# A change to a kernel

A Trainium2 kernel in Tile. Each change is traced through the code before it is run; then its result is given, and at the end why.

## The inputs

From the reference program:

~~~python
D_MODEL = 1024
BATCH = 1
SEQ = 256
DEPTH = 2
N_MIXERS = 2
N_SSD = (DEPTH + 1) // 2
N_FOX = DEPTH // 2
EPS = 1e-6
SSD_EXPAND = 2
SSD_D_INNER = SSD_EXPAND * D_MODEL
SSD_HEAD_DIM = 64
SSD_HEADS = SSD_D_INNER // SSD_HEAD_DIM
SSD_GROUPS = 4
SSD_HPG = SSD_HEADS // SSD_GROUPS
SSD_STATE = 128
SSD_CONV = 4
SSD_CHUNK = 128
SSD_CONV_DIM = SSD_D_INNER + 2 * SSD_GROUPS * SSD_STATE
SSD_IN_DIM = SSD_D_INNER + SSD_CONV_DIM + SSD_HEADS
FOX_HEAD_DIM = 64
FOX_HEADS = D_MODEL // FOX_HEAD_DIM
FOX_D = FOX_HEADS * FOX_HEAD_DIM
FOX_IN_DIM = 4 * FOX_D + FOX_HEADS
Q_BLOCK = 128
D_FF = 2816
FFN_CONV = 3
DEPTH_2 = 1
N_META = 16
BLOCK = 128
MLA_HEADS = 8
QK_NOPE = 64
QK_ROPE = 32
V_HEAD = 64
Q_LORA = 256
KV_LORA = 128
ROPE_THETA = 10000.0
MLA_WIDTH = MLA_HEADS * V_HEAD
CONV_CH = 512
CONV_K = 31
CONV_WIDTH = CONV_CH
MIX_WIDTH = MLA_WIDTH + CONV_WIDTH
IN_COLS = 2 * CONV_CH + Q_LORA + KV_LORA + QK_ROPE
N_KEYS = 128
N_EXPERTS = N_KEYS * N_KEYS
PEER_HEADS = 8
def setup_inputs(seed=0):
    out = dict(first_inputs(seed))
    for name, value in second_inputs(seed + 1).items():
        if name != "x":
            out[name + "_2"] = value
    return out
def setup_inputs(seed=0):
    import zlib
    import numpy as np
    out = dict(_drawn_inputs(seed))
    spreads = {}
    factors = {'mix_norm_g': 3.358,
     'ffn_norm_g': 4.5,
     'ssd_conv_b': 3.243,
     'ssd_norm_g': 4.706,
     'fox_q_norm_g': 8.0,
     'fox_k_norm_g': 8.0,
     'ffn_conv_b': 6.569,
     'g_mix_norm_2': 3.02,
     'g_q_2': 5.916,
     'g_kv_2': 3.88,
     'conv_b_2': 3.1,
     'g_conv_ln_2': 13.636,
     'b_conv_ln_2': 13.439,
     'g_out_attn_2': 16.05,
     'g_out_conv_2': 16.586,
     'g_ffn_norm_2': 32.053,
     'g_final_2': 7.969}
    for name, (base, spread) in spreads.items():
        noise = np.random.default_rng([zlib.crc32(name.encode()), seed]).standard_normal(out[name].shape)
        drawn = base * np.exp(spread * noise) if base else spread * noise
        out[name] = __import__('jax').numpy.asarray(drawn.astype(out[name].dtype))
    for name, factor in factors.items():
        out[name] = (out[name] * factor).astype(out[name].dtype)
    return out
~~~

## The kernel

This version passes the check below. Parts that the changes do not touch are left out, as marked.

~~~python
import math
from contextlib import ExitStack, nullcontext
import numpy as np
import concourse.bass as bass
import concourse.tile as tile
from concourse import mybir
from concourse._compat import with_exitstack
F32 = mybir.dt.float32
F32R = mybir.dt.float32r
BF16 = mybir.dt.bfloat16
I32 = mybir.dt.int32
U32 = mybir.dt.uint32
AF = mybir.ActivationFunctionType
OP = mybir.AluOpType
AX = mybir.AxisListType
PSUM = bass.MemoryType.PSUM
P = 128
D = 1024
KD = D // P
T = 256
EPS = 1e-6
NEG = -1e30
FF = 22
HM = 64
NM = 16
TM = T + NM
# ... lines 27 to 33 stand in the diff
NCAND = sum(WID)
# ... lines 35 to 41 stand in the diff
ROWS = {}
def _rows(name, n):
    ROWS[name] = (sum(c for _, c in ROWS.values()), n)
for _n, _c in (("mix_g0", D), ("mix_g1", D), ("ffn_g0", D), ("ffn_g1", D), ("ssd_ng", 2048), ("final_g", D),
               ("mix2_g", D), ("ffn2_g", D), ("final2_g", D), ("ssd_d", 32), ("gq2", 256), ("gkv2", 128),
               ("cln_g", 512), ("cln_b", 512), ("oattn_g", 512), ("oconv_g", 512)):
    _rows(_n, _c)
NROW = sum(c for _, c in ROWS.values())
@with_exitstack
def tile_body(ctx, tc, A, out):
    nc = tc.nc
    const = ctx.enter_context(tc.tile_pool(name="const", bufs=1))
    hpool = ctx.enter_context(tc.tile_pool(name="hpool", bufs=1))
    dram = ctx.enter_context(tc.tile_pool(name="dram", bufs=1, space=bass.MemoryType.DRAM))
    h = [hpool.tile([P, D], F32, name=f"h{t}") for t in range(2)]
    wraw = ctx.enter_context(tc.tile_pool(name="wraw", bufs=4))
    wspl = ctx.enter_context(tc.tile_pool(name="wspl", bufs=3))
    xpool = ctx.enter_context(tc.tile_pool(name="xpool", bufs=1))
    nctx = tc.tile_pool(name="npool", bufs=2)
    npool = nctx.__enter__()
    ps_mm = ctx.enter_context(tc.tile_pool(name="ps_mm", bufs=4, space=PSUM))
    ps_t = ctx.enter_context(tc.tile_pool(name="ps_t", bufs=3, space=PSUM))
# ... lines 64 to 68 left out
    ident = const.tile([P, P], F32, name="ident")
    nc.vector.tensor_scalar(ident, jmp, 0.0, None, op0=OP.is_equal)
    identr = const.tile([P, P], F32R, name="identr")
    nc.vector.tensor_copy(identr, ident)
    pick = const.tile([P, 32], F32R, name="pick")
    amask = npool.tile([P, TM], F32, name="amask", bufs=1)
    nc.vector.memset(amask[:, :TM - P], 0.0)
    nc.vector.tensor_scalar(amask[:, TM - P:], jmp, 0.0, NEG, op0=OP.is_gt, op1=OP.mult)
# ... lines 77 to 82 left out
    def col(name, i=0, n=1):
        o = PCOLS[name][0] + i
        return pcol[:, o:o + n]
    def row_dma(dst, name, eng=None):
        o, n = ROWS[name]
        src = A["rowp"]
        (eng or nc.scalar).dma_start(dst, bass.AP(tensor=src.tensor, offset=src.offset + o, ap=[[0, P], [1, n]]))
    def row(pool, name, tag=None, bufs=1):
        t = pool.tile([P, ROWS[name][1]], F32, name=tag or ("row_" + name), bufs=bufs)
# ... lines 92 to 98 stand in the diff
            lo = wspl.tile([P, PIECE], F32R, name="lo", bufs=2)
        else:
            hi, lo = keep[:, 0], keep[:, 1]
        nc.sync.dma_start(raw[:, :width], src)
        last[1] = nc.scalar.activation(hi[:, :width], raw[:, :width], AF.Copy)
        last[0] = nc.vector.tensor_tensor(lo[:, :width], raw[:, :width], hi[:, :width].bitcast(F32), op=OP.subtract)
        return [a[:, :width].rearrange("p (a b) -> p a b", a=shape) for a in (hi, lo)]
    def split(dst_hi, dst_lo, src):
        nc.scalar.activation(dst_hi, src, AF.Copy)
        nc.vector.tensor_tensor(dst_lo, src, dst_hi.bitcast(F32), op=OP.subtract)
    def mm_a(ps, w, xT, nk=KD):
# ... lines 110 to 114 left out
    def mm_b(ps, xT, k, cols, whi, wlo, first, last):
        c0, c1 = cols
        nc.tensor.matmul(ps, lhsT=xT[:, k, 0, c0:c1], rhs=whi, start=first, stop=False)
        nc.tensor.matmul(ps, lhsT=xT[:, k, 0, c0:c1], rhs=wlo, start=False, stop=False)
        nc.tensor.matmul(ps, lhsT=xT[:, k, 1, c0:c1], rhs=whi, start=False, stop=last)
    def rstd_of(pool, ss, n, rows=P):
        w = ss.shape[-1]
        ms = pool.tile([P, 8], F32, name="ms", bufs=2)
        nc.vector.tensor_scalar(ms[:rows, :w], ss, 1.0 / n, EPS, op0=OP.mult, op1=OP.add)
        r = pool.tile([P, 8], F32, name="rstd", bufs=2)
        nc.gpsimd.tensor_tensor(r[:rows, :w], ms[:rows, :w], nhalf[:rows, :w], op=OP.pow)
        return r[:rows, :w]
    def norm_rows(pool, src, dst, g, rows=P, scr=None):
        n = src.shape[-1]
        ss = pool.tile([P, 1], F32, name="nss", bufs=2)
        nc.scalar.activation(dst if scr is None else scr, src, AF.Square, accum_out=ss[:rows])
        r = rstd_of(pool, ss[:rows], n, rows)
        nc.vector.scalar_tensor_tensor(dst, src, r, g[:rows], op0=OP.mult, op1=OP.mult)
    def to_T(src, nk, xT, c0, k0=0, rows=P):
        step = 512 // rows if rows < P else 4
        for k in range(0, nk, step):
            m = min(step, nk - k)
            ps = ps_t.tile([P, 512], F32, name="pst")
            pv = ps[:, :m * rows].rearrange("p (k c) -> p k c", k=m)
            for j in range(m):
                nc.tensor.transpose(pv[:, j, :], src[:, (k + j) * P:(k + j + 1) * P], ident[:rows, :rows])
            split(xT[:, k0 + k:k0 + k + m, 0, c0:c0 + rows], xT[:, k0 + k:k0 + k + m, 1, c0:c0 + rows], pv)
# ... lines 142 to 162 left out
    def residual(t, c, acc):
        s = h[t][:, cut(c)]
        crit[0] = nc.vector.tensor_tensor(s, acc, s, op=OP.add)
        h_stat(t, c)
    def normed_tile(t, g, xT, c0):
        hn = npool.tile([P, D], F32, name="hn")
        for c in range(2):
            i = nc.vector.scalar_tensor_tensor(hn[:, cut(c)], h[t][:, cut(c)], stat[:, t, 6:7], g[:, cut(c)],
                                               op0=OP.mult, op1=OP.mult)
            to_T(hn[:, cut(c)], 4, xT, c0 + t * P, k0=4 * c)
        return i
    def normed_T(gname, xT, c0=0):
        g = gains.pop(gname)
        for t in range(2):
            normed_tile(t, g, xT, c0)
    def both_norms(t, c, acc):
# ... lines 179 to 181 left out
        crit[0] = nc.vector.tensor_tensor(a, acc, b, op=OP.add)
# ... lines 183 to 185 left out
        if c:
            nc.vector.scalar_tensor_tensor(st[:, 6:7], st[:, 2:3], EPS, st[:, 5:6], op0=OP.mult, op1=OP.add)
            nc.vector.tensor_copy(st[:, 7:8], st[:, 2:3])
            nc.gpsimd.tensor_tensor(st[:, 6:8], st[:, 6:8], nhalf[:, :2], op=OP.pow)
    def keep_tiles(pool, n, *names):
        return [lambda name=name: pool.tile([P, 2, PIECE], F32R, name=name, bufs=1)
                for name in [*names, *(f"keep{j}" for j in range(n - len(names)))]]
    def out_proj(src, nk, yT, keep, fin=residual, order=None):
        order = order or list(range(nk))
        acc = [ps_mm.tile([P, 512], F32, name="mm") for _ in range(4)]
        held = []
        def mms(j, w, t, cs=(0, 1)):
            hi, lo = w
            for c in cs:
                mm_b(acc[2 * t + c], yT, order[j], (t * P, (t + 1) * P), hi[:, c, :], lo[:, c, :], j == 0,
# ... lines 201 to 207 stand in the diff
                return
            held.append((j, w))
            if j == nk - 1:
                for c in range(2):
                    fin(0, c, acc[c])
                for c in range(2):
                    for jj, w in held:
                        mms(jj, w, 1, (c,))
                    fin(1, c, acc[2 + c])
        return [lambda j=j: item(j) for j in range(nk)]
    def new_xT(n=T):
        return xpool.tile([P, KD, 2, TM], F32R, name="xT")[:, :, :, :n]
    late = []
    def defer(f, n=1):
        late.append([n, f])
# ... lines 223 to 231 left out
    def run(items):
        for f in items:
            f()
            tick()
    def weave(items, side, behind=False):
        side = [f if isinstance(f, tuple) else (1.0, f) for f in side]
        total, done, spent = sum(c for c, _ in side), 0, 0.0
        for i, f in enumerate(items):
            f()
            while done < len(side) and (i == len(items) - 1 or spent + side[done][0] <= (i + 1) * total / len(items)):
                spent += side[done][0]
                with tc.issue_after(last[0].ins) if behind else nullcontext():
                    side[done][1]()
                done += 1
            tick()
    def a_block(src, xT):
        w = weight(src, KD)
        ps = ps_mm.tile([P, 512], F32, name="mm")[:, :xT.shape[-1]]
        mm_a(ps, w, xT)
        return ps
    def causal(ps, acc, taps, cw, cb):
        nc.scalar.activation(acc, ps, AF.Identity, scale=cw[:, taps - 1:taps], bias=cb)
# ... lines 254 to 257 left out
    def b_block(src, n, xT, cols, evac):
        acc = []
        def item(q):
            if q == 0:
                acc.extend(ps_mm.tile([P, 512], F32, name="mm") for _ in cols)
# ... lines 263 to 272 left out
    def b_first(src, xT, pool, evac):
# ... lines 274 to 277 left out
            acc = ps_mm.tile([P, 512], F32, name="mm")
# ... lines 279 to 282 left out
        def turn(f):
            pt = ps_t.tile([P, 2, T], F32, name="pst")
# ... lines 285 to 296 left out
    def rowbc(ps, rows, r, more=None):
# ... lines 298 to 300 left out
    def softplus(pool, dst, src, shape):
        a = pool.tile([P, T], F32, name="sp_a")
        rows, n = shape
        av = a[:rows, :n]
        nc.scalar.activation(av, src, AF.Abs)
        nc.scalar.activation(av, av, AF.Exp, scale=-1.0)
        nc.scalar.activation(av, av, AF.Ln, bias=1.0)
        nc.vector.scalar_tensor_tensor(dst, src, 0.0, av, op0=OP.max, op1=OP.add)
# ... lines 309 to 312 left out
    def ssd():
        with ExitStack() as es:
# ... lines 315 to 350 left out
            pk = ps_t.tile([P, 512], F32, name="pst")
# ... lines 352 to 375 left out
            for c in range(2):
                s = slice(c * P, (c + 1) * P)
                pc = ps_t.tile([P, 4, P], F32, name="pst")
# ... lines 379 to 382 left out
            pb = ps_t.tile([P, 4, P], F32, name="pst")
# ... lines 384 to 387 left out
            def xs_items(g):
                hs = slice(8 * g, 8 * g + 8)
                px = []
                def item(j):
                    if j == 0:
                        px.extend(ps_t.tile([P, 4, P], F32, name="pst") for _ in range(2))
# ... lines 394 to 401 left out
                    for c in range(2):
                        pv = px[c].rearrange("p a (b d) -> p (a b) d", b=2)
# ... lines 404 to 408 left out
            def chain(g):
# ... lines 410 to 412 left out
                def decay(hp):
                    if hp % 2 == 0:
                        M[hp // 2] = sb.tile([P, 4, 2, P], F32, name="mt", bufs=2)
                    pr = ps_t.tile([P, 2, 2, P], F32, name="pst")
                    for j in range(2):
                        hh = 8 * g + 2 * hp + j
                        rowbc(pr[:, j].rearrange("p c l -> p (c l)"), acsr, hh, later)
                    for j in range(2):
                        hh = 8 * g + 2 * hp + j
                        for c in range(2):
                            nc.scalar.activation(M[hp // 2][:, 2 * (hp % 2) + j, c, :], pr[:, j, c, :], AF.Exp,
                                                 bias=nacs[:, c, hh:hh + 1])
# ... lines 425 to 428 left out
                def state():
# ... lines 430 to 433 left out
                    pst = ps_t.tile([P, 512], F32, name="pst")
# ... lines 435 to 437 left out
                    po = ps_t.tile([P, 512], F32, name="pst")
# ... lines 439 to 445 left out
                        py = ps_t.tile([P, 256], F32, name="pst")
# ... lines 447 to 459 left out
                def scale(r):
# ... lines 461 to 478 left out
    def ffn(i):
        with ExitStack() as es:
# ... lines 481 to 494 left out
            for f in range(FF):
                sg = g4[:, f] if f < 4 else sb.tile([P, T], F32, name="sg", bufs=2)
# ... lines 497 to 515 left out
    def fox():
        with ExitStack() as es:
# ... lines 518 to 521 left out
            def qk_items(w, n):
# ... lines 523 to 531 left out
                def scale(t, r):
# ... lines 533 to 536 left out
                    for pq in range(0, 4, 2):
                        pt = ps_t.tile([P, 2, T], F32, name="pst")
# ... lines 539 to 546 left out
            first = qk_items(1, 0)
# ... lines 548 to 559 left out
            pk = ps_t.tile([P, 512], F32, name="pst")
# ... lines 561 to 564 left out
            bias = [sb.tile([P, 16, (i + 1) * P], F32, name=f"bias{i}") for i in range(2)]
            def bias_item(hp):
                pr = ps_t.tile([P, 2, T], F32, name="pst")
                for j in range(2):
                    hh = 2 * hp + j
                    rowbc(pr[:, j, :], cumr, hh)
                for j in range(2):
                    hh = 2 * hp + j
# ... lines 573 to 591 left out
            rs = sb.tile([P, 2, 16], F32, name="rs")
            def attend(hg):
                PT, PO, ZZ = {}, {}, {}
                heads = [(8 * hg + 4 * a + r, 8 * hg + 4 * a + r + 2) for a in range(2) for r in range(2)]
                def scores(i, pr):
                    n = (i + 1) * P
                    sp = ps_t.tile([P, 2, T], F32, name="pst")[:, :, :n]
                    for j, hh in enumerate(pr):
                        r0 = HM * (hh % 2)
                        nc.tensor.matmul(sp[:, j], lhsT=qT[r0:r0 + HM, hh // 2, i * P:(i + 1) * P],
                                         rhs=kT[r0:r0 + HM, hh // 2, :n], start=True, stop=True)
                    z = sb.tile([P, 2, T], F32, name="z", bufs=3)[:, :, :n]
                    mx = sb.tile([P, 2], F32, name="mx", bufs=3)
                    for j, hh in enumerate(pr):
                        nc.vector.tensor_tensor_reduce(z[:, j], sp[:, j], bias[i][:, hh, :], scale=-1.0, scalar=-NEG,
                                                       op0=OP.add, op1=OP.min, accum_out=mx[:, j:j + 1])
                        nc.scalar.activation(z[:, j], z[:, j], AF.Exp, scale=-1.0, bias=mx[:, j:j + 1],
                                             accum_out=rs[:, i, hh:hh + 1])
                    ZZ[i, pr] = z
                def flip(i, pr):
                    pt = ps_t.tile([P, 2, 2, P], F32, name="pst")
                    for j in range(2):
                        for kt in range(i + 1):
                            nc.tensor.transpose(pt[:, j, kt, :], ZZ[i, pr][:, j, kt * P:(kt + 1) * P], ident)
                    PT[i, pr] = sb.tile([P, 2, 2, P], F32, name="pT", bufs=2)
                    nc.scalar.activation(PT[i, pr][:, :, :i + 1, :], pt[:, :, :i + 1, :], AF.Copy)
                def values(i, pr):
                    if pr == heads[0]:
                        PO[i] = ps_t.tile([P, 8, HM], F32, name="po", bufs=1)
                    for j, hh in enumerate(pr):
                        for kt in range(i + 1):
                            nc.tensor.matmul(PO[i][:, hh % 8, :], lhsT=PT[i, pr][:, j, kt, :],
                                             rhs=v[:, kt, hh * HM:(hh + 1) * HM], start=(kt == 0), stop=(kt == i))
                def done(i):
                    hs = slice(8 * hg, 8 * hg + 8)
                    nc.vector.reciprocal(rs[:, i, hs], rs[:, i, hs])
                    o = sb.tile([P, 512], F32, name="o", bufs=2)
                    nc.vector.tensor_tensor(o.rearrange("p (a d) -> p a d", d=HM), PO[i],
                                            rs[:, i, hs, None].to_broadcast([P, 8, HM]), op=OP.mult)
                    nc.vector.tensor_tensor(o, o, gt[:, i, hg * 512:(hg + 1) * 512], op=OP.mult)
                    to_T(o, 4, oT, i * P, k0=4 * hg)
                steps = [(i, pr) for i in range(2) for pr in heads]
                out = []
                for j in range(len(steps) + 3):
                    if j < len(steps):
                        out.append(lambda x=steps[j]: scores(*x))
                    if 0 <= j - 1 < len(steps):
                        out.append(lambda x=steps[j - 1]: flip(*x))
                    if 0 <= j - 2 < len(steps):
                        out.append(lambda x=steps[j - 2]: values(*x))
                        if steps[j - 2][1] == heads[-1]:
                            out.append(lambda i=steps[j - 2][0]: done(i))
                return out
            weave(first[2:] + qk_items(0, 0) + v_items(0), [lambda hp=hp: bias_item(hp) for hp in range(8)])
            run(g_items(0))
            weave(qk_items(1, 1) + qk_items(0, 1) + v_items(1) + g_items(1), attend(0))
            load_gain("ffn_g1")
            o = out_proj(A["w_foxo"], KD, oT, keep_tiles(sb, 3, "bias0"))
            weave(o[:4], attend(1))
            run(o[4:])
    def mix2():
        with ExitStack() as es:
            sb = es.enter_context(tc.tile_pool(name="mix2", bufs=1))
            xT = new_xT(TM)
            nc.vector.tensor_copy(xT[:, :, :, :NM], metaT)
            normed_T("mix2_g", xT, NM)
            for t in range(2):
                nc.vector.tensor_scalar(h[t], h[t], stat[:, t, 7:8], None, op0=OP.mult)
            tiles = [(NM, NM + P), (NM + P, TM), (0, P)]
            rope = sb.tile([P, 3, 32], F32, name="rope")
            nc.scalar.dma_start(rope, A["rope"])
            gq = row(sb, "gq2")
            gkv = row(sb, "gkv2")
            lg, lb, cg = row(sb, "cln_g"), row(sb, "cln_b"), row(sb, "oconv_g")
# ... lines 666 to 709 stand in the diff
            tmp = sb.tile([P, 8, 16], F32, name="rtmp")
            def rotate(dst, src, cos, sin, tm):
                nc.vector.tensor_tensor(dst[..., :16], src[..., :16], cos, op=OP.mult)
                nc.vector.tensor_tensor(tm, src[..., 16:], sin, op=OP.mult)
                nc.vector.tensor_tensor(dst[..., :16], dst[..., :16], tm, op=OP.subtract)
                nc.vector.tensor_tensor(dst[..., 16:], src[..., 16:], cos, op=OP.mult)
                nc.vector.tensor_tensor(tm, src[..., :16], sin, op=OP.mult)
                nc.vector.tensor_tensor(dst[..., 16:], dst[..., 16:], tm, op=OP.add)
            def norm_later(src, dst, g, n, then, half=False):
                w = src.shape[-1]
                ss = sb.tile([P, 1], F32, name="nss", bufs=4)
                nc.scalar.activation(dst, src, AF.Square, accum_out=ss)
                r = sb.tile([P, 1], F32, name="nr", bufs=4)
                f = 4.0 if half else 1.0
                nc.vector.tensor_scalar(ss, ss, 1.0 / w, f * EPS, op0=OP.mult, op1=OP.add)
                nc.gpsimd.tensor_tensor(r, ss, nhalf[:, :1], op=OP.pow)
                def rest():
                    nc.vector.scalar_tensor_tensor(dst, src, r, g, op0=OP.mult, op1=OP.mult)
                    then(dst)
                defer(rest, n)
            def low_rank():
                acc, W = [], {}
                def mms(q, ts):
                    hi, lo = W[q]
                    for j in range(2):
                        k = 2 * q + j
                        for i in ts:
                            n0 = 256 if i == 2 else 0
                            mm_b(acc[i][:, n0:416], xT, k, tiles[i], hi[:, j, n0:], lo[:, j, n0:], k == 0, k == KD - 1)
                def first():
                    acc.extend(ps_mm.tile([P, 512], F32, name="mm") for _ in range(3))
                    for q in range(2):
                        W[q] = weight(A["w_c2"][q], 2, width=832)
                    for ts in ((0, 2), (1,)):
                        for q in range(2):
                            mms(q, ts)
                def item(q):
                    W[q] = weight(A["w_c2"][q], 2, width=832)
                    mms(q, (0, 2, 1))
                def parts():
                    for i in range(3):
                        z = sb.tile([P, 416], F32, name="z2", bufs=2)
                        n0 = 256 if i == 2 else 0
# ... lines 753 to 769 stand in the diff
                    hi, lo = weight(A["w_uq"][k], 2, width=768)
                    for t in range(2):
# ... lines 772 to 778 stand in the diff
                    qr = sb.tile([P, 8, 32], F32, name="qr", bufs=1)
                    cos = rope[:, t, None, :16].to_broadcast([P, 8, 16])
# ... lines 781 to 786 stand in the diff
                            nc.tensor.transpose(pt[:96, j, :], q[:, hq + j, :], ident)
                        nc.scalar.activation(qT[:, hq:hq + 4, t * P:(t + 1) * P], pt[:96], AF.Copy)
            def key_values():
# ... lines 790 to 836 stand in the diff
                if hh == 0:
                    PO[i] = ps_t.tile([P, 8, HM], F32, name="po", bufs=1)
                for kt in range(i + 2):
                    nc.tensor.matmul(PO[i][:, hh, :], lhsT=PT[i, hh][:, kt, :],
                                     rhs=v[:, (2, 0, 1)[kt], hh * HM:(hh + 1) * HM], start=(kt == 0),
                                     stop=(kt == i + 1))
            def attn_done(i):
                nc.vector.reciprocal(rs[:, i], rs[:, i])
                o = sb.tile([P, 512], F32, name="o2", bufs=1)
# ... lines 846 to 869 stand in the diff
                nc.vector.bn_stats(bs, pc)
                nc.vector.bn_aggr(mv, bs)
                r = rstd_of(sb, mv[:, 1:], 1.0)
                nc.vector.scalar_tensor_tensor(ln, pc, mv[:, :1], lg, op0=OP.subtract, op1=OP.mult)
                def rest():
                    nc.vector.scalar_tensor_tensor(ln, ln, r, lb, op0=OP.mult, op1=OP.add)
                    th = sb.tile([P, 512], F32, name="on", bufs=2)
# ... lines 877 to 891 stand in the diff
            run(o[4:])
    def peer():
        with ExitStack() as es:
            xT = new_xT()
            normed_T("ffn2_g", xT)
            nctx.__exit__(None, None, None)
            sb = es.enter_context(tc.tile_pool(name="peer", bufs=1))
# ... lines 899 to 903 left out
            wk = es.enter_context(tc.tile_pool(name="peer_w", bufs=2))
            spill = dram.tile([30, P, 4, T], F32, name="spill")
            def u_items(n):
                pu = []
                def item(q):
                    if q % 2 == 0:
                        pu[:] = [ps_mm.tile([P, 2, T], F32, name="mm")]
                    mm_a(pu[0][:, q % 2], weight(A["u"][4 * n + q], KD), xT)
# ... lines 912 to 916 left out
            with ExitStack() as e1:
                s1 = e1.enter_context(tc.tile_pool(name="peer_r", bufs=1))
                keys = s1.tile([P, 8, 2, P], F32, name="keys")
                for p in range(2):
                    nc.gpsimd.memset(keys[(1 - p) * HM:(2 - p) * HM, :, p], 0.0)
                    nc.scalar.dma_start(keys[p * HM:(p + 1) * HM, :, p], A["keys"][p * HM:(p + 1) * HM])
                qT = s1.tile([P, 8, T], F32, name="qT")
                def q_block(f):
                    nc.scalar.activation(qT[:, f, :], a_block(A["w_pq"][f], xT), AF.Copy)
                def route(t):
# ... lines 927 to 936 left out
                    def scores(hq):
                        ps = ps_t.tile([P, 2, 2, P], F32, name="pst")
                        for j in range(2):
                            nc.tensor.matmul(ps[:, j].rearrange("p a n -> p (a n)"),
                                             lhsT=qT[:, hq + j, t * P:(t + 1) * P],
                                             rhs=keys[:, hq + j].rearrange("p a n -> p (a n)"), start=True, stop=True)
                        SC[hq] = s1.tile([P, 2, 2, P], F32, name="sc", bufs=2)
                        nc.scalar.activation(SC[hq], ps, AF.Copy)
# ... lines 945 to 980 left out
                    def finish():
# ... lines 982 to 988 left out
                        pt = ps_t.tile([P, 4, P], F32, name="pst")
# ... lines 990 to 1011 left out
                U = [f for n in range(32) for f in u_items(n)]
# ... lines 1013 to 1036 left out
                pg = ps_t.tile([P, NB, P], F32, name="pst")
# ... lines 1038 to 1049 left out
            rows = [4 * n + j for n in (30, 31, *range(30)) for j in range(4)]
# ... lines 1051 to 1061 left out
            def first():
# ... lines 1063 to 1068 left out
            acc = [ps_mm.tile([P, 512], F32, name="mm") for _ in range(4)]
# ... lines 1070 to 1111 left out
def _lay_a(w, idx=None):
    k, n = w.shape
    if idx is not None:
        w = w[:, idx]
        n = w.shape[1]
    return np.ascontiguousarray(w.reshape(k // P, P, n // P, P).transpose(2, 1, 0, 3)).reshape(n // P, P, -1)
def _lay_b(w):
    k, n = w.shape
    a = w.reshape(k // 256, 2, P, n // 512, 512).transpose(3, 0, 2, 1, 4)
    return np.ascontiguousarray(a).reshape(n // 512, k // 256, P, 1024)
def _twice(w):
    o = np.zeros((w.shape[0], P), w.dtype)
    o[:, :w.shape[1]] = w
    o[:, 32:32 + w.shape[1]] = w
    return o
def _layout(inputs):
    g = {k: np.asarray(v) for k, v in inputs.items()}
# ... lines 1129 to 1133 left out
    o["w_ssdo"] = g["ssd_w_out"][0].reshape(16, P, D)
# ... lines 1135 to 1137 left out
    o["w_foxo"] = g["fox_w_out"][0].reshape(KD, P, D)
    for i in range(2):
        a = _lay_a(g["ffn_w_up"][i])
        o[f"w_up{i}"] = np.ascontiguousarray(a.reshape(2, FF, P, 1024).transpose(1, 0, 2, 3))
        o[f"w_up{i}"][:4, 0] = _lay_b(g["ffn_w_up"][i][:, :512])[0]
        o[f"w_dn{i}"] = g["ffn_w_down"][i].reshape(FF, P, D)
    w = g["w_in_2"][0]
    o["w_ab"] = np.ascontiguousarray(_lay_a(w[:, :1024]).reshape(2, 4, P, 1024).transpose(1, 0, 2, 3))
# ... lines 1146 to 1151 stand in the diff
    o["keys"] = np.ascontiguousarray(g["peer_keys_2"][0].transpose(1, 3, 0, 2)).reshape(P, 8, P)
    o["u"] = _lay_a(g["peer_u_2"][0].T)
    o["v"] = g["peer_v_2"][0].reshape(P, P, D)
    pc = np.zeros((P, NPCOL), np.float32)
    def put(name, a):
        c, n = PCOLS[name]
        pc[:a.shape[0], c:c + n] = a.reshape(a.shape[0], n)
    put("ssd_cw", g["ssd_conv_w"][0].reshape(4, 24, P).transpose(2, 1, 0))
# ... lines 1160 to 1167 stand in the diff
    put("dt_bias", _twice(g["ssd_dt_bias"][:1]).T)
    put("a_log", _twice(g["ssd_a_log"][:1]).T)
    put("b_f", _twice(g["fox_b_f"][:1]).T)
    o["pcol"] = pc
    rp = {"mix_g0": g["mix_norm_g"][0], "mix_g1": g["mix_norm_g"][1], "ffn_g0": g["ffn_norm_g"][0],
          "ffn_g1": g["ffn_norm_g"][1], "ssd_ng": g["ssd_norm_g"][0], "final_g": g["final_norm_g"],
          "mix2_g": g["g_mix_norm_2"][0], "ffn2_g": g["g_ffn_norm_2"][0], "final2_g": g["g_final_2"],
          "ssd_d": g["ssd_d"][0], "gq2": g["g_q_2"][0], "gkv2": g["g_kv_2"][0], "cln_g": g["g_conv_ln_2"][0],
          "cln_b": g["b_conv_ln_2"][0], "oattn_g": g["g_out_attn_2"][0], "oconv_g": g["g_out_conv_2"][0]}
    o["rowp"] = np.concatenate([rp[k] for k in ROWS])
    half = 16
    freq = np.float32(10000.0) ** (-np.arange(half, dtype=np.float32) / np.float32(half))
    pos = np.stack([NM + np.arange(P), NM + P + np.arange(P), np.arange(P)], 1).astype(np.float32)
    ang = pos[:, :, None] * freq
    o["rope"] = np.concatenate([np.cos(ang), np.sin(ang)], axis=-1).astype(np.float32)
    return {k: np.ascontiguousarray(v) for k, v in o.items()}
def kernel(**inputs):
# ... lines 1185 to 1189 left out
    A = {k: nc.dram_tensor("in_" + k, a.shape, mybir.dt.from_np(a.dtype), kind="ExternalInput").ap()
         for k, a in arrays.items()}
    out = nc.dram_tensor("out_0", (1, T, D), F32, kind="ExternalOutput").ap()
    with _tile.TileContext(nc) as tc:
        tile_body(tc, A, out)
    r = _run(nc, [{"in_" + k: a for k, a in arrays.items()}], core_ids=[0])
    return r.results[0]["out_0"]
~~~

## The check

Each version is built for the chip and then run in the instruction-level simulator with its race detector on. The run must end, and the outputs must be finite and agree with the reference within bounds. A version can fail by a data race, a semaphore race, a deadlock, NaN or inf, wrong values, a read of memory that it has not written, or a refusal by the build. The simulator fills memory that was never written with NaN and refuses most reads of bytes that still belong to an earlier tile. Tile gives a tile its slot at its first write; tiles of one tag take their slots in the order in which the code first writes them, while other ready work may be reordered; a deadlock over slots is found when the kernel is built.

## Change 1, to the kernel above

~~~diff
--- before.py
+++ after.py
@@ -27,7 +27,7 @@
 PIECE = 1024
 CONV_K = 31
 NTAP = 8
-CD = 0
+CD = 1
 NRT = 72
 NU = 125
 WID = [16 // (i + 1) for i in range(16)]
@@ -35,7 +35,7 @@
 PCOLS = {}
 def _cols(name, n):
     PCOLS[name] = (sum(c for _, c in PCOLS.values()), n)
-for _n, _c in (("ssd_cw", 24 * 4), ("ssd_cb", 24), ("ffn_cw", 2 * FF * 3), ("ffn_cb", 2 * FF), ("c2w", 16 * NTAP),
+for _n, _c in (("ssd_cw", 24 * 4), ("ssd_cb", 24), ("ffn_cw", 2 * FF * 3), ("ffn_cb", 2 * FF),
                ("c2b", 4), ("fox_qg", 1), ("fox_kg", 1), ("dt_bias", 1), ("a_log", 1), ("b_f", 1)):
     _cols(_n, _c)
 NPCOL = sum(c for _, c in PCOLS.values())
@@ -92,7 +92,18 @@
         row_dma(t, name)
         return t
     last, crit = [None, None], [None, None]
+    pre, plan = [], []
     def weight(src, shape, width=PIECE, keep=None):
+        if pre:
+            s, w = pre.pop()
+            assert (s.tensor.name, s.offset) == (src.tensor.name, src.offset)
+        else:
+            w = load(src, shape, width, keep)
+        if plan:
+            pre.append((plan[0][0], load(*plan.pop(0))))
+        return w
+    def load(src, shape, width=PIECE, keep=None):
+        keep = keep() if callable(keep) else keep
         raw = wraw.tile([P, PIECE], F32, name="raw")
         if keep is None:
             hi = wspl.tile([P, PIECE], F32R, name="hi")
@@ -201,7 +212,7 @@
                      j == nk - 1)
         def item(j):
             h = j - (nk - len(keep))
-            w = weight(src[order[j]], 2, keep=keep[h]() if h >= 0 else None)
+            w = weight(src[order[j]], 2, keep=keep[h] if h >= 0 else None)
             mms(j, w, 0)
             if h < 0:
                 mms(j, w, 1)
@@ -666,44 +677,39 @@
             og = row(sb, "oattn_g")
             cT = sb.tile([P, 4, T], F32, name="cT")
             UW = TM + CONV_K
-            eye = sb.tile([P, 32], F32, name="eye")
-            nc.vector.tensor_tensor(eye, ident[:, :32], ident[:, 32:64], op=OP.add)
-            for q in (64, 96):
-                nc.vector.tensor_tensor(eye, eye, ident[:, q:q + 32], op=OP.add)
-            U, V, DG = {}, {}, {}
+            U, V, DG, CP = {}, {}, {}, {}
+            def diagonals():
+                for p in range(2):
+                    d = sb.tile([P, 2, 4 * NTAP, 32], F32, name=f"dg{p}")
+                    nc.scalar.dma_start(d, A["c2d"][p])
+                    DG[2 * p], DG[2 * p + 1] = d[:, 0], d[:, 1]
             def ab(f):
-                pre = []
+                first = []
                 def second():
                     pb = a_block(A["w_ab"][f, 1], xT)
                     sg = sb.tile([P, TM], F32, name="sg", bufs=2)
                     nc.scalar.activation(sg, pb, AF.Tanh, scale=0.5)
                     nc.vector.tensor_scalar(sg, sg, 0.5, 0.5, op0=OP.mult, op1=OP.add)
                     u = sb.tile([P, UW], F32, name="cu", bufs=2)
-                    nc.gpsimd.memset(u[:, :CONV_K - 1], 0.0)
-                    nc.gpsimd.memset(u[:, UW - 1:], 0.0)
-                    i = nc.vector.tensor_tensor(u[:, CONV_K - 1:UW - 1], pre[0], sg, op=OP.mult)
+                    nc.vector.memset(u[:, :CONV_K - 1], 0.0)
+                    nc.vector.memset(u[:, UW - 1:], 0.0)
+                    nc.vector.tensor_tensor(u[:, CONV_K - 1:UW - 1], first[0], sg, op=OP.mult)
                     d = dram.tile([P, UW], F32, name=f"cud{f}")
                     nc.gpsimd.dma_start(d, u)
                     V[f] = sb.tile([P, 4, UW - 3 - NM], F32, name="cv", bufs=2)
                     for s in range(4):
                         nc.gpsimd.dma_start(V[f][32 * s:32 * s + 32],
                                             d[:, NM + s:UW - 3 + s].rearrange("(q c) t -> c q t", q=4))
-                    if f % 2 == 0:
-                        DG["tile"] = sb.tile([P, 2, 4 * NTAP, 32], F32, name=f"dg{f // 2}")
-                    DG[f] = DG["tile"][:, f % 2]
-                    with tc.issue_after(i.ins):
-                        nc.gpsimd.tensor_tensor(DG[f], eye[:, None].to_broadcast([P, 4 * NTAP, 32]),
-                                                col("c2w", 4 * NTAP * f, 4 * NTAP)[:, :, None]
-                                                .to_broadcast([P, 4 * NTAP, 32]), op=OP.mult)
-                return [lambda: pre.append(a_block(A["w_ab"][f, 0], xT)), second]
-            def taps(f):
-                pc = ps_t.tile([P, 512], F32, name="pst")[:, :T]
-                for m in range(NTAP):
+                return [lambda: first.append(a_block(A["w_ab"][f, 0], xT)), second]
+            def taps(f, m0, m1):
+                if m0 == 0:
+                    CP[f] = ps_mm.tile([P, 512], F32, name="mm")[:, :T]
+                for m in range(m0, m1):
                     for q in range(4):
-                        nc.tensor.matmul(pc[32 * q:32 * q + 32], lhsT=DG[f][:, q * NTAP + m],
-                                         rhs=V[f][:, q, 4 * m:4 * m + T], start=(m == 0),
-                                         stop=(m == NTAP - 1))
-                nc.scalar.activation(cT[:, f, :], pc, AF.Identity, bias=col("c2b", f))
+                        nc.tensor.matmul(CP[f][32 * q:32 * q + 32], lhsT=DG[f][:, q * NTAP + m],
+                                         rhs=V[f][:, q, 4 * m:4 * m + T], start=(m == 0), stop=(m == NTAP - 1))
+                if m1 == NTAP:
+                    nc.scalar.activation(cT[:, f, :], CP[f], AF.Identity, bias=col("c2b", f))
             cqT = sb.tile([P, 2, 2, T], F32R, name="cqT")
             ckT = sb.tile([P, 1, 2, 3 * P], F32R, name="ckT")
             kr = sb.tile([P, 3, 32], F32, name="kr")
@@ -753,17 +759,19 @@
                         nc.scalar.activation(z[:, n0:], acc[i][:, n0:416], AF.Copy)
                         if i < 2:
                             cq = sb.tile([P, 256], F32, name="cq", bufs=2)
-                            norm_later(z[:, :256], cq, gq, 1, lambda a, i=i: to_T(a, 2, cqT, i * P))
+                            norm_later(z[:, :256], cq, gq, 2, lambda a, i=i: to_T(a, 2, cqT, i * P))
                         ck = sb.tile([P, P], F32, name="ck", bufs=3)
-                        norm_later(z[:, 256:384], ck, gkv, 1, lambda a, i=i: to_T(a, 1, ckT, i * P))
+                        norm_later(z[:, 256:384], ck, gkv, 2, lambda a, i=i: to_T(a, 1, ckT, i * P))
                         rotate(kr[:, i, :], z[:, 384:416], rope[:, i, :16], rope[:, i, 16:], tmp[:, 0, :])
                 def last():
                     item(3)
                     parts()
                 return [first, lambda: item(2), last]
+            kk = sb.tile([P, KD * 2 * T], F32, name="mT")[:, :3 * 768].rearrange("p (i a b) -> p i a b", i=3, a=8)
             qT = sb.tile([P, 8, T], F32, name="qT2")[:96]
             kT = sb.tile([96, 8, TM], F32, name="kT2")
             v = sb.tile([P, 3, 512], F32, name="v2")
+            Q, K = {}, {}
             def queries():
                 qa = [ps_mm.tile([P, 512], F32, name="mm")[:, :384] for _ in range(4)]
                 for k in range(2):
@@ -772,7 +780,7 @@
                         for c in range(2):
                             mm_b(qa[2 * t + c], cqT, k, (t * P, (t + 1) * P), hi[:, c, :], lo[:, c, :], k == 0, k == 1)
                 for t in range(2):
-                    q = sb.tile([P, 8, 96], F32, name="q2", bufs=2)
+                    q = Q[t] = sb.tile([P, 8, 96], F32, name="q2", bufs=2)
                     for c in range(2):
                         nc.scalar.activation(q[:, 4 * c:4 * c + 4, :], qa[2 * t + c].rearrange("p (a b) -> p a b", a=4),
                                              AF.Copy)
@@ -781,6 +789,9 @@
                     sin = rope[:, t, None, 16:].to_broadcast([P, 8, 16])
                     rotate(qr, q[:, :, HM:], cos, sin, tmp)
                     nc.vector.tensor_copy(q[:, :, HM:], qr)
+            def turn_q():
+                for t in range(2):
+                    q = Q[t]
                     for hq in range(0, 8, 4):
                         pt = ps_t.tile([P, 4, P], F32, name="pst")
                         for j in range(4):
@@ -790,47 +801,46 @@
                 hi, lo = weight(A["w_ukv"], 2)
                 for i in range(3):
                     rows = P if i < 2 else NM
-                    c0 = (NM, NM + P, 0)[i]
-                    k = sb.tile([P, 8, 96], F32, name="q2", bufs=2)
+                    k = K[i] = kk[:, i]
                     for c in range(2):
                         ps = ps_mm.tile([P, 512], F32, name="mm")
                         mm_b(ps, ckT, 0, (i * P, (i + 1) * P), hi[:, c, :], lo[:, c, :], True, True)
                         pv = ps.rearrange("p (a b) -> p a b", a=4)
                         nc.scalar.activation(k[:, 4 * c:4 * c + 4, :HM], pv[:, :, :HM], AF.Copy)
-                        nc.scalar.activation(v[:, i, c * 256:(c + 1) * 256].rearrange("p (a b) -> p a b", a=4),
-                                             pv[:, :, HM:], AF.Copy)
+                        nc.scalar.activation(v[:rows, i, c * 256:(c + 1) * 256].rearrange("p (a b) -> p a b", a=4),
+                                             pv[:rows, :, HM:], AF.Copy)
                     nc.vector.tensor_copy(k[:, :, HM:], kr[:, i, None, :].to_broadcast([P, 8, 32]))
+            def turn_k():
+                for i in range(3):
+                    rows = P if i < 2 else NM
+                    c0 = (NM, NM + P, 0)[i]
+                    k = K[i]
                     for hq in range(0, 8, 4):
                         pt = ps_t.tile([P, 4, P], F32, name="pst")
                         for j in range(4):
                             nc.tensor.transpose(pt[:96, j, :rows], k[:rows, hq + j, :], ident[:rows, :rows])
                         nc.scalar.activation(kT[:, hq:hq + 4, c0:c0 + rows], pt[:96, :, :rows], AF.Copy)
-            mT = sb.tile([P, KD, 2, T], F32R, name="mT")
             scale = 96 ** -0.5
-            zs = [sb.tile([P, 3 * P], F32, name=f"za{b}") for b in range(3)]
-            for zt in zs:
-                nc.vector.memset(zt[:, NM:P], 0.0)
+            nc.vector.memset(v[:, 2], 0.0)
+            zs = {}
             rs = sb.tile([P, 2, 8], F32, name="rs")
             PT, PO = {}, {}
             def scores(i, hh):
                 n = NM + (i + 1) * P
                 sp = ps_t.tile([P, 512], F32, name="pst")
                 nc.tensor.matmul(sp[:, :n], lhsT=qT[:, hh, i * P:(i + 1) * P], rhs=kT[:, hh, :n], start=True, stop=True)
-                z = sb.tile([P, TM], F32, name="zz", bufs=3)
+                z = sb.tile([P, TM], F32, name="zz", bufs=4)
                 mx = sb.tile([P, 1], F32, name="mx", bufs=3)
                 nc.vector.tensor_tensor_reduce(z[:, :n], sp[:, :n], amask[:, TM - n:], scale=-scale, scalar=-NEG,
                                                op0=OP.add, op1=OP.min, accum_out=mx)
-                za = zs[(8 * i + hh) % 3]
-                r2 = sb.tile([P, 2], F32, name="r2", bufs=3)
-                nc.scalar.activation(za[:, :NM], z[:, :NM], AF.Exp, scale=-1.0, bias=mx, accum_out=r2[:, :1])
-                nc.scalar.activation(za[:, P:P + n - NM], z[:, NM:n], AF.Exp, scale=-1.0, bias=mx,
-                                     accum_out=r2[:, 1:])
-                nc.vector.tensor_tensor(rs[:, i, hh:hh + 1], r2[:, :1], r2[:, 1:], op=OP.add)
+                nc.scalar.activation(z[:, :n], z[:, :n], AF.Exp, scale=-1.0, bias=mx, accum_out=rs[:, i, hh:hh + 1])
+                zs[i, hh] = z
             def flip(i, hh):
-                za = zs[(8 * i + hh) % 3]
+                za = zs.pop((i, hh))
                 pt = ps_t.tile([P, 4, P], F32, name="pst")
                 for kt in range(i + 2):
-                    nc.tensor.transpose(pt[:, kt, :], za[:, kt * P:(kt + 1) * P], ident)
+                    o = max(0, NM + (kt - 1) * P)
+                    nc.tensor.transpose(pt[:, kt, :], za[:, o:o + P], ident)
                 PT[i, hh] = sb.tile([P, 3, P], F32, name="pT", bufs=3)
                 nc.scalar.activation(PT[i, hh][:, :i + 2, :], pt[:, :i + 2, :], AF.Copy)
             def values(i, hh):
@@ -846,24 +856,12 @@
                 nc.vector.tensor_tensor(o.rearrange("p (a d) -> p a d", d=HM), PO[i],
                                         rs[:, i, :, None].to_broadcast([P, 8, HM]), op=OP.mult)
                 on = sb.tile([P, 512], F32, name="on", bufs=2)
-                norm_later(o, on, og, 3, lambda a: to_T(a, 4, mT, i * P))
-            def attn_items():
-                out = []
-                for j in range(18):
-                    if j < 16:
-                        out.append(lambda i=j // 8, a=j % 8: scores(i, a))
-                    if 0 < j < 17:
-                        out.append(lambda i=(j - 1) // 8, a=(j - 1) % 8: flip(i, a))
-                    if j > 1:
-                        out.append(lambda i=(j - 2) // 8, a=(j - 2) % 8: values(i, a))
-                        if j in (9, 17):
-                            out.append(lambda i=(j - 2) // 8: attn_done(i))
-                return out
+                norm_later(o, on, og, 3 if i == 0 else 1, lambda a: to_T(a, 4, mT, i * P))
             def conv_done(t):
                 pc = ps_t.tile([P, 4, P], F32, name="pst")
                 for f in range(4):
                     nc.tensor.transpose(pc[:, f, :], cT[:, f, t * P:(t + 1) * P], ident)
-                ln = sb.tile([P, 768], F32, name="q2", bufs=2)[:, :512]
+                ln = sb.tile([P, 512], F32, name="ln", bufs=2)
                 pc = pc.rearrange("p a b -> p (a b)")
                 bs = sb.tile([P, 6], F32, name="bs", bufs=2)
                 mv = sb.tile([P, 2], F32, name="mv", bufs=2)
@@ -877,15 +875,36 @@
                     nc.scalar.activation(th, ln, AF.Tanh, scale=0.5)
                     nc.vector.scalar_tensor_tensor(ln, th, 1.0, ln, op0=OP.add, op1=OP.mult)
                     cn = sb.tile([P, 512], F32, name="on", bufs=2)
-                    norm_later(ln, cn, cg, CD, lambda a: to_T(a, 4, mT, t * P, k0=4), half=True)
+                    norm_later(ln, cn, cg, 2 * CD, lambda a: to_T(a, 4, mT, t * P, k0=4), half=True)
                 defer(rest, CD)
-            C = [[lambda f=f: taps(f)] for f in range(4)]
             B = [ab(f) for f in range(4)]
-            S = attn_items()
-            run(low_rank() + B[0])
-            run([queries] + B[1] + [key_values] + B[2] + C[0] + B[3])
-            o = out_proj(A["w_out2"], KD, mT, keep_tiles(sb, 3, "qT2", "dg0", "dg1"), order=[4, 5, 6, 7, 0, 1, 2, 3])
-            weave(S, C[1] + C[2] + C[3] + [lambda: conv_done(0), lambda: conv_done(1)] + o[:2])
+            order = [4, 5, 6, 7, 0, 1, 2, 3]
+            keep = keep_tiles(sb, 3, "qT2", "dg0", "dg1")
+            lr = low_rank()
+            lr[0]()
+            es.enter_context(tc.manual_schedule(engines={mybir.EngineType.PE}))
+            ab_pieces = [[(A["w_ab"][f, a], KD) for a in range(2)] for f in range(4)]
+            plan.extend([(A["w_c2"][3], 2, 832)] + ab_pieces[0] + ab_pieces[1] + [(A["w_uq"][k], 2, 768) for k in range(2)]
+                        + ab_pieces[2][:1] + [(A["w_ukv"], 2)] + ab_pieces[2][1:] + ab_pieces[3]
+                        + [(A["w_out2"][k], 2, PIECE, keep[j - 5] if j > 4 else None) for j, k in enumerate(order)])
+            diagonals()
+            run(lr[1:] + B[0] + B[1] + [queries, B[2][0], key_values, turn_q, B[2][1], turn_k])
+            mT = sb.tile([P, KD, 2, T], F32R, name="mT")
+            o = out_proj(A["w_out2"], KD, mT, keep, order=order)
+            fill = {0: B[3][:1], 1: [lambda: taps(0, 0, 4)], 2: [lambda: taps(0, 4, 8)], 3: B[3][1:],
+                    4: [lambda: taps(1, 0, 4)], 5: [lambda: taps(1, 4, 8)], 6: [lambda: taps(2, 0, 4)],
+                    7: [lambda: taps(2, 4, 8)], 8: [lambda: taps(3, 0, 4)], 9: [lambda: taps(3, 4, 8)],
+                    10: [lambda: conv_done(0)], 11: [lambda: conv_done(1)], 16: o[:1], 17: o[1:2]}
+            for j in range(19):
+                if j < 16:
+                    scores(j // 8, j % 8)
+                run(fill.get(j, [lambda: None]))
+                if 0 <= j - 2 < 16:
+                    flip((j - 2) // 8, (j - 2) % 8)
+                if 0 <= j - 3 < 16:
+                    values((j - 3) // 8, (j - 3) % 8)
+                    if j - 3 in (7, 15):
+                        attn_done((j - 3) // 8)
             load_gain("ffn2_g")
             run(o[2:4])
             flush()
@@ -1146,6 +1165,12 @@
     o["w_c2"] = np.ascontiguousarray(w[:, 1024:].reshape(4, 2, P, 416).transpose(0, 2, 1, 3)).reshape(4, P, 832)
     o["w_uq"] = g["w_uq_2"][0].reshape(2, P, 768)
     o["w_ukv"] = g["w_ukv_2"][0]
+    w = np.concatenate([g["conv_w_2"][0].reshape(CONV_K, 512), np.zeros((1, 512), np.float32)])
+    w = w.reshape(8, 4, 4, 4, 32).transpose(1, 4, 2, 3, 0)
+    d = np.zeros((4, 32, 4, 4, 8, 32), np.float32)
+    for c in range(32):
+        d[:, c, :, :, :, c] = w[:, c]
+    o["c2d"] = d.reshape(P, 2, 2, 32, 32).transpose(1, 0, 2, 3, 4)
     o["w_out2"] = g["w_out_2"][0].reshape(KD, P, D)
     o["w_pq"] = _lay_a(g["peer_wq_2"][0])
     o["w_pq"][:4] = _lay_b(g["peer_wq_2"][0][:, :512])[0]
@@ -1160,8 +1185,6 @@
     put("ssd_cb", g["ssd_conv_b"][0].reshape(24, P).T)
     put("ffn_cw", g["ffn_conv_w"].reshape(2, 3, FF, P).transpose(3, 0, 2, 1))
     put("ffn_cb", g["ffn_conv_b"].reshape(2, FF, P).transpose(2, 0, 1))
-    w = np.concatenate([g["conv_w_2"][0].reshape(CONV_K, 512), np.zeros((1, 512), np.float32)])
-    put("c2w", w.reshape(NTAP, 4, 16, 32).transpose(1, 3, 2, 0).reshape(P, -1))
     put("c2b", g["conv_b_2"][0].reshape(4, P).T)
     put("fox_qg", np.tile(g["fox_q_norm_g"][0], 2)[:, None])
     put("fox_kg", np.tile(g["fox_k_norm_g"][0], 2)[:, None])
~~~

### Trace

**Step 1. Hunks in order.**
- `CD = 1` changes two defer counts. `c2w` leaves `PCOLS` and the `put` calls (128 columns).
- `weight` becomes a one-deep prefetcher over `pre`/`plan`. `load` does the old work on `raw`, `hi`, `lo`, or a kept tile.
- `out_proj` passes `keep[h]` uncalled.
- `eye` and the on-chip diagonals go. `diagonals()` DMAs `c2d` into `dg0`, `dg1`.
- `ab`: memsets move to VectorE. `taps(f, m0, m1)` is split and uses tag `mm`.
- Low-rank defers go from 1 to 2.
- `kk` takes tag `mT`. `queries`/`key_values` lose their transposes to `turn_q`/`turn_k`.
- `v[:, 2]` is zeroed. `za` and `r2` go; `zz` has 4 slots.
- `ln` gets its own tag. The driver loop is explicit, under `manual_schedule` for PE.
- The host builds `c2d`.

**Step 2. Do the prefetched weights match their consumers?** `lr[0]()` runs with `plan` empty and loads `w_c2[0]` and `[1]`. `item(2)` finds `pre` empty, loads `w_c2[2]`, then prefetches `w_c2[3]`. `item(3)` pops it and prefetches ab(0,0). Next come ab01, ab10, ab11, uq0, uq1, ab20, ukv, ab21, ab30, ab31, then out2 in order 4,5,6,7,0,1,2,3. The consumers are `B[0] + B[1] + [queries, B[2][0], key_values, turn_q, B[2][1], turn_k]`, then `B[3][:1]` at j=0, `B[3][1:]` at j=3, and `o`. Every pop meets its source, with shapes 832, KD, 768, 2. The tuple evaluates `plan[0][0]` before `plan.pop(0)`. At `o[7]` the plan is empty, so `peer` starts clean.

**Step 3. Can two `lo` slots carry the prefetch?** In `queries`, k=0 uses uq0 while uq1 is loaded. At k=1 ab20 is loaded after the k=0 matmuls in code, so uq0 has no later reader. At `item(2)` the loads of `w_c2[2]` and `[3]` replace `[0]` and `[1]`, whose matmuls are in `first`. At most two pairs are live.

**Step 4. Kept tiles.** `keep[j - 5] if j > 4` agrees with `h = j - (nk - len(keep))` = j-5. The j=5 load is written inside `o[4]`, after all scores, so `qT2` is dead. `dg0` and `dg1` are dead after j=9. Each has 2·1024·4 = 8192 bytes, the same as `qT2` (8·256·4) and `dg` (2·32·32·4).

**Step 5. Is `c2d` the same matrix?** Taps reshape to (m 8, s 4) and channels to (f 4, q 4, c 32); the transpose gives (s, c, f, q, m). `d[:, c, :, :, :, c] = w[:, c]` fills (s, f, q, m). Reshaped, the partition is 32s+c and the 32 middle entries are 8q+m, read by `DG[f][:, q * NTAP + m]`. `V[f]` partition 32s+c holds shift s and channel c. The final shape is (2, 128, 2, 32, 32), and `A["c2d"][p]` matches `d`. Every byte is written before use.

**Step 6. Split taps in PSUM.** For each q the first write has `start=(m == 0)` into quadrant q, and m=4..7 come one trip later. The Trainium skill's PSUM page states that a `first_mm` matmul clears bits only in the bank and the quadrants it writes. Between the halves, other matmuls go to other tiles, hence other banks. The sum survives.

**Step 7. PSUM slots under fixed PE order.** `mm` has 4 slots. At j=0, B[3] holds one until j=3, and CP[0] holds another at j=1,2. `out_proj` creates four tiles early, but they are first written at j=16, after CP[3] was copied at j=9. In `key_values` one slot is held by B[2][0], and six tiles rotate through three slots with ACT evacuations. Low-rank holds three, and B[0][1] waits for an ACT copy. `pst` is 3 slots and `po` 1: 8 banks in all.

**Step 8. Could `z2`/`nr` close a cycle?** The third `z` (2 slots) waits for the readers of z0, which include the deferred `scalar_tensor_tensor`. The fifth `nr` (4 slots) waits for that same instruction on r0. It needs no PE instruction, only r0 and z0, so both open. Deferred two ticks, the transposes still precede `queries`, which follows B[1].

**Step 9. `cv` with two slots.** V[2] is written in B[2][1] and waits for `taps(0)` at j=2. Between them stand `turn_k`, scores 0..2 and B[3][0], none of which reads V[2]. V[3] likewise waits for `taps(1)` at j=5 and is read at j=8. The `cu` tiles wait only for their DMAs out.

**Step 10. `on` with two slots.** `tick` is left out, so both readings are tried. Firing on the n-th tick: cn0 is live, then A from `attn_done(0)`, so th1 at tick 11 waits for cn0's transposes at tick 12, while cn1's are at tick 13. Firing one tick later: cn0 and A are transposed at 14, cn1 at 15. In both, the freeing PE work precedes the dependent PE work. Conv halves land in `mT` by tick 15, before `o[:1]` at j=16. The attention half of i=1 precedes `o[4]` through `flush()`.

**Step 11. The new attention layout.** For i=0, n=144: kt=0 reads `za[:, 0:128]`, kt=1 reads 16:144. For i=1, n=272: kt=2 reads 144:272. All lie below n. Chunk 0 carries 112 extra real keys; do they count twice? They meet `v[16:, 2]`, zeroed by `nc.vector.memset(v[:, 2], 0.0)`, and `v[:rows, ...]` rewrites only 16 rows. Exponentials are finite, so the products are 0. The row sum runs over n once.

**Step 12. `zz`, `pT` and `kk`.** z of trip j is flipped at j+2: three live, four slots. `pT` has two live of three. `kk` and `mT` are both 16384 bytes; `kk` is last read in `turn_k`, and `mT` is first written after j=10. `kk` uses 2304 of 4096 columns. Q[0] and Q[1] fill the two `q2` slots until `turn_q`, and keys no longer use that tag.

**Step 13. Space.** Added: `ln` 4096, `zz` 1088. Removed: `za` 4608, `c2w` 512, `eye` 128, `r2` small. There is no growth.

**Step 14. Weighing.** No fault was found. The riskiest new access is the chunk 0 transpose over real keys, closed by the memset of `v[:, 2]`. The fixed PE order is the other risk, and in every slot wait traced the freeing PE work, if any is needed, precedes the dependent PE work. How `manual_schedule` behaves is not visible. The forecast is a pass.

Verdict before the run: it passes the check (chance of passing: 82 in 100).

### Result

The version passed the check. It also gave the right result on a Trainium2 chip.

## Why change 1 passed

A near version read memory that it had not written, or went out of bounds:

~~~text
RuntimeError: Attempt to read data for sbuf tensor mT_8308 (id: 1140) accessed memory that's potentially conflicting with
  - mT_7715 (line 770, id: 1060)
~~~

From that version to this one:

~~~diff
--- before.py
+++ after.py
@@ -28,5 +28,5 @@
 CONV_K = 31
 NTAP = 8
-CD = 3
+CD = 1
 NRT = 72
 NU = 125
@@ -876,5 +876,5 @@
                     nc.vector.scalar_tensor_tensor(ln, th, 1.0, ln, op0=OP.add, op1=OP.mult)
                     cn = sb.tile([P, 512], F32, name="on", bufs=2)
-                    norm_later(ln, cn, cg, CD, lambda a: to_T(a, 4, mT, t * P, k0=4), half=True)
+                    norm_later(ln, cn, cg, 2 * CD, lambda a: to_T(a, 4, mT, t * P, k0=4), half=True)
                 defer(rest, CD)
             B = [ab(f) for f in range(4)]
@@ -895,5 +895,5 @@
                     4: [lambda: taps(1, 0, 4)], 5: [lambda: taps(1, 4, 8)], 6: [lambda: taps(2, 0, 4)],
                     7: [lambda: taps(2, 4, 8)], 8: [lambda: taps(3, 0, 4)], 9: [lambda: taps(3, 4, 8)],
-                    11: [lambda: conv_done(0)], 12: [lambda: conv_done(1)], 16: o[:1], 17: o[1:2]}
+                    10: [lambda: conv_done(0)], 11: [lambda: conv_done(1)], 16: o[:1], 17: o[1:2]}
             for j in range(19):
                 if j < 16:
~~~

The easiest place to break is `mT`. `o[:1]` runs at j=16 with `order` starting at 4, so it reads block 4 of `mT` for both row halves. Only the deferred `to_T(a, 4, mT, t * P, k0=4)` writes that block.

`CD = 1`, `2 * CD` and `10: [lambda: conv_done(0)], 11: [lambda: conv_done(1)]` keep it right. Each trip ticks once through `run(fill.get(j, ...))`, so the second half is due at tick 13 if a deferral fires on its n-th tick, or at 15 if one tick later. Both precede j=16.

In the near version `conv_done(1)` ran at j=12 with waits of 3 and 3. Its transposes were due at tick 17 at the earliest under the same counting. `tick()` follows `f()`, and `o[0]` had already traced its matmuls, so no write stood before them for Tile to order against.

The message names a read of `mT_8308` against `mT_7715`. These are the two tiles of tag `mT`: the output operand and `kk`, whose bytes still lay there. The attention half had already given the new tile its slot, but wrote only blocks 0 to 3. The exact block is likely; the message does not print it.

The deciding rule comes from the code and the message: dependencies follow the order of writing, and a deferral must be traced before its reader.

The trace in hindsight. Step 10 decided it: it counted the deferrals under two readings of `tick` and placed the conv halves in `mT` by tick 15, before `o[:1]` at j=16. That is the place the near version broke. Step 10 leaned on `tick`, which is left out, and step 14 on the unseen behaviour of `manual_schedule`; the pass settles that the fixed PE order builds without a cycle here. Step 14 ranked the chunk 0 transpose as the riskiest access, while the near run shows the deferred writes of `mT` as the narrow place. The chip run gave the right result too, so the split accumulation of `taps` in step 6 and the zeroed rows of `v[:, 2]` in step 11 also hold there.

To carry over. Where writes are deferred by a count of ticks and a consumer sits at a fixed trip, count tick by tick from the start trip through all deferrals for the last producer, with each firing one tick later where `tick` is left out, and check that the last one falls before the consumer's trip. Do so especially when the tile reuses a tag, since the old tile's bytes are then what an early read meets.
